# A change to a kernel

A Trainium2 kernel in raw Bass for eight cores. Each change is traced through the code before it is run; then its result is given, and at the end why.

## The inputs

From the reference program:

~~~python
D_MODEL = 1024
BATCH = 1
SEQ = 1024
DEPTH = 1
HEAD_DIM = 64
N_Q_HEADS = 8
N_KV_HEADS = 2
Q_PER_KV = N_Q_HEADS // N_KV_HEADS
ATTN_WIDTH = N_Q_HEADS * HEAD_DIM
KV_WIDTH = N_KV_HEADS * HEAD_DIM
WINDOW = 128
BLOCK = 128
ROPE_THETA = 500000.0
ROT_DIM = HEAD_DIM // 4
POOL_WINDOWS = (2, 4, 8, 16)
N_POOL_GROUPS = len(POOL_WINDOWS)
POOL_WIDTH = D_MODEL - ATTN_WIDTH
POOL_GROUP_WIDTH = POOL_WIDTH // N_POOL_GROUPS
MIX_WIDTH = ATTN_WIDTH + POOL_WIDTH
IN_PROJ_WIDTH = ATTN_WIDTH + 2 * KV_WIDTH + POOL_WIDTH
D_FF = 2816
FFN_RESIDUAL_WEIGHT = 0.5
LN_EPS = 1e-5
DEEPNORM_ALPHA = (2.0 * DEPTH) ** 0.25
DEEPNORM_BETA = (8.0 * DEPTH) ** -0.25
N_SUBLAYERS = 3
ADA_WIDTH = 3 * N_SUBLAYERS * D_MODEL
NEG_INF = -1e30
kernel_name = "hymba_swa_sink_multiscale_pool_macaron_deepnorm_adaln"
_drawn_inputs = setup_inputs
def setup_inputs(seed: int = 0) -> dict:
    key = jax.random.key(seed)
    ks = jax.random.split(key, 24)
    L, D = DEPTH, D_MODEL
    def nrm(k, shape, scale):
        return jax.random.normal(k, shape, jnp.float32) * scale
    v_cols = jnp.ones((IN_PROJ_WIDTH,), jnp.float32).at[
        ATTN_WIDTH + KV_WIDTH:ATTN_WIDTH + 2 * KV_WIDTH].set(DEEPNORM_BETA)
    return {
        "x": nrm(ks[0], (BATCH, SEQ, D), 1.0),
        "c": nrm(ks[1], (BATCH, D), 1.0),
        "w_ada": nrm(ks[2], (L, D, ADA_WIDTH), 0.1 * D ** -0.5),
        "b_ada": nrm(ks[3], (L, ADA_WIDTH), 0.01),
        "ffn1_w1": nrm(ks[4], (L, D, D_FF), D ** -0.5),
        "ffn1_w3": nrm(ks[5], (L, D, D_FF), D ** -0.5),
        "ffn1_w2": nrm(ks[6], (L, D_FF, D), DEEPNORM_BETA * D_FF ** -0.5),
        "ln1_g": 1.0 + nrm(ks[7], (L, D), 0.05),
        "ln1_b": nrm(ks[8], (L, D), 0.05),
        "w_in": nrm(ks[9], (L, D, IN_PROJ_WIDTH), D ** -0.5) * v_cols,
        "b_in": nrm(ks[10], (L, IN_PROJ_WIDTH), 0.01),
        "attn_sinks": nrm(ks[11], (L, N_Q_HEADS), 0.5),
        "w_pool": nrm(ks[12], (L, N_POOL_GROUPS, POOL_GROUP_WIDTH, POOL_GROUP_WIDTH), POOL_GROUP_WIDTH ** -0.5),
        "pool_scale": 1.0 + nrm(ks[13], (L, POOL_WIDTH), 0.1),
        "w_out": nrm(ks[14], (L, MIX_WIDTH, D), DEEPNORM_BETA * MIX_WIDTH ** -0.5),
        "b_out": nrm(ks[15], (L, D), 0.01),
        "ln2_g": 1.0 + nrm(ks[16], (L, D), 0.05),
        "ln2_b": nrm(ks[17], (L, D), 0.05),
        "ffn2_w1": nrm(ks[18], (L, D, D_FF), D ** -0.5),
        "ffn2_w3": nrm(ks[19], (L, D, D_FF), D ** -0.5),
        "ffn2_w2": nrm(ks[20], (L, D_FF, D), DEEPNORM_BETA * D_FF ** -0.5),
        "ln3_g": 1.0 + nrm(ks[21], (L, D), 0.05),
        "ln3_b": nrm(ks[22], (L, D), 0.05),
    }
def setup_inputs(seed=0):
    import zlib
    import numpy as np
    out = dict(_drawn_inputs(seed))
    spreads = {}
    factors = {'b_ada': 8.0, 'b_in': 21.408, 'attn_sinks': 30.059, 'b_out': 7.036}
    for name, (base, spread) in spreads.items():
        noise = np.random.default_rng([zlib.crc32(name.encode()), seed]).standard_normal(out[name].shape)
        drawn = base * np.exp(spread * noise) if base else spread * noise
        out[name] = __import__('jax').numpy.asarray(drawn.astype(out[name].dtype))
    for name, factor in factors.items():
        out[name] = (out[name] * factor).astype(out[name].dtype)
    return out
~~~

## The kernel

This version passes the check below. Parts that the changes do not touch are left out, as marked.

~~~python
import concourse.bass as bass
from concourse import mybir
from contextlib import ExitStack
NCORES = 8
P = 128
D = 1024
S = 1024
KC = D // P
H = 512
FF = 2816
BLOCKS = FF // (2 * P)
HEAD = 64
NH = 8
PER_KV = 4
IN_W = 1280
# ... lines 16 to 18 left out
PREV, OWN = 0, 1
ZA, ZB, ZC = BLOCKS, BLOCKS + 1, BLOCKS + 2
G0 = BLOCKS + 3
PANELS = G0 + BLOCKS
Z_COLS = {ZA: (0, 512), ZB: (512, 512), ZC: (1024, 256)}
Z_K, Z_V, Z_Q = 0, 128, 512
Z_POOL = (256, 384, 1024, 1152)
Z_PREV_W = 768
# ... lines 27 to 33 stand in the diff
LATE = (GT1, GT2, SH2, SC2, SH3, SC3, GT3)
GATES = (GT1, GT2, GT3)
PIECES = EARLY + 2 * len(LATE)
def unit_half(a):
# ... lines 38 to 57 stand in the diff
        order += [("w2", BLOCKS + b)] + ([("w", G0 + b + 5)] if b + 5 < BLOCKS else [])
        if b == BLOCKS - 4:
            order.append(("ada", ADA_END))
# ... lines 61 to 69 stand in the diff
NT = 578
U1, U2P, U2O, U3 = 0, 8, 12, 16
def above(eng, sem, n):
    if n > 0:
        eng.wait_ge(sem, n)
def layer(nc, t, o_out):
    f32, f32r, u32 = mybir.dt.float32, mybir.dt.float32r, mybir.dt.uint32
    ALU, ACT, AX = mybir.AluOpType, mybir.ActivationFunctionType, mybir.AxisListType
    cur = [(nc.sbuf_base + 31) // 32 * 32]
    def at(name, shape, dtype, offset=None):
        size = 4
        for x in shape[1:]:
            size *= x
        if offset is None:
            offset = cur[0]
            cur[0] += (size + 31) // 32 * 32
        return nc.alloc_sbuf_tensor_at(name, shape, dtype, offset=offset)
    raw_at = cur[0]
# ... lines 88 to 94 stand in the diff
    h = [at(f"h{i}", [P, D], f32) for i in range(2)]
    tmp = at("tmp", [P, D], f32)
    turned = tmp.rearrange("p (k n) -> p k n", n=P)
    gate = at("gate", [P, D], f32)
    c_row = at("c_row", [P, D], f32)
    c_one = tmp[0:1, :]
    g3_row, b3_row = (piece[(len(STREAM) - RAW) % RAW][:, i] for i in range(2))
    gated = at("gated", [P, 2, 2 * P], f32)
    halves_turned = (turned[:, 0:KC // 2], turned[:, KC // 2:KC])
    diagonal = (halves_turned, halves_turned, (gated.rearrange("p i (j n) -> p (i j) n", n=P), halves_turned[1]))
    gt_hi = [at(f"gt_hi{i}", [P, 2, P], f32r) for i in range(2)]
    gt_lo = [at(f"gt_lo{i}", [P, 2, P], f32r) for i in range(2)]
    tables = at("tables", [P, NT], f32)
    vec = at("vec", [P, NV], f32)
# ... lines 109 to 114 stand in the diff
    small = at("small", [P, 8 + 2 * 28 + KC], f32)
    warm = small[:, 5:6]
    mean_var, var_eps, half_pow, rstd = small[:, 0:2], small[:, 2:3], small[:, 3:4], small[:, 4:5]
    row_max, neg_max, sink_sh, sink_exp, row_sum, denom, recip = (
# ... lines 119 to 125 left out
    cur[0] = over
# ... lines 127 to 136 left out
    cur[0] = max(cur[0], end)
    assert cur[0] <= nc.sbuf_usable_end, (cur[0], nc.sbuf_usable_end)
    ident = tables[:, T_ID:T_ID + P]
    z = (z_prev, z_own)
    ctx = ExitStack()
    with ctx:
# ... lines 143 to 153 stand in the diff
        x_t, u32_ok, uh_ok, u_ready = sem("x_t"), sem("u32_ok"), sem("uh_ok"), sem("u_ready")
        up_done, silu_ok, g_ok, t_done, gh_ok, gl_ok, down_done = (sem(n) for n in (
            "up_done", "silu_ok", "g_ok", "t_done", "gh_ok", "gl_ok", "down_done"))
        part_done, gated_sum, ln_in, ln_stat, ln_mv, ln_var, ln_rstd, n_ok, nt_done = (sem(n) for n in (
            "part_done", "gated_sum", "ln_in", "ln_stat", "ln_mv", "ln_var", "ln_rstd", "n_ok", "nt_done"))
        z_done, z_ok, rope_part, rope_ok, kt_done, kt_ok, qt_done, qt_ok = (sem(n) for n in (
            "z_done", "z_ok", "rope_part", "rope_ok", "kt_done", "kt_ok", "qt_done", "qt_ok"))
        diff_done, diff_ok, pool_done, pooled_ok = (sem(n) for n in ("diff_done", "diff_ok", "pool_done", "pooled_ok"))
        sink_ok, sc_done, prev_ok, sel_ok, max_ok, neg_ok, sd_ok, exp_ok, den_ok, rec_ok, prob_ok = (sem(n) for n in (
            "sink_ok", "sc_done", "prev_ok", "sel_ok", "max_ok", "neg_ok", "sd_ok", "exp_ok", "den_ok", "rec_ok", "prob_ok"))
        pt_done, pt_ok, pv_done, attn_ok, turned_ok = (sem(n) for n in ("pt_done", "pt_ok", "pv_done", "attn_ok", "turned_ok"))
        res_t, res_ok, keep_ok = sem("res_t"), sem("res_ok"), sem("keep_ok")
        last_in, centred, out_ok, stored = sem("last_in"), sem("centred"), sem("out_ok"), sem("stored")
        UP, TR = 4, 6
# ... lines 168 to 170 left out
        def part_of(cols, bank):
            return ps[:, bank, 0:cols.stop - cols.start]
        NORM_BANKS = ((0, 1), (6, 7), (6, 7), (6, 7))
        RES_BANKS = {1: (6, 7), 2: (0, 1)}
        def step(e):
# ... lines 176 to 182 stand in the diff
                return z_done, {ZA: 2, ZB: 3, ZC: 5}[w]
            return up_done, E2 + w - G0 + 1
        def down_through(e):
            if e < E2 and GATINGS[e][0] == BLOCKS - 1:
                return part_done, PARTS_BEFORE[GATINGS[e][1] + 1]
            return down_done, e + 1 - sum(b == BLOCKS - 1 for b, _ in GATINGS[:e])
        def w2_used(v):
# ... lines 190 to 209 stand in the diff
        def _(sp):
            def load(n):
                kind, x = STREAM[n]
                if n >= RAW:
                    sp.wait_ge(*used(n - RAW))
                dst = raw[n % RAW]
                if kind == "ada":
                    dst, src = piece[n % RAW], t["ada"][x]
                elif kind == "wo":
                    src = t["w_out"][x]
                elif x < BLOCKS:
                    src = t["up"][0, x]
                elif x < G0:
                    src = t["w_in"][:, :, Z_COLS[x][0]:Z_COLS[x][0] + Z_COLS[x][1]]
# ... lines 224 to 253 stand in the diff
            sp.wait_ge(stored, 32)
        @block.gpsimd
        def _(pool):
            pool.memset(ones[:, :], 1.0).then_inc(ones_ok, 1)
            pool.memset(half_pow, -0.5).then_inc(ones_ok, 1)
            def rows(dst, name, landed):
                pool.dma_start(dst, t[name].broadcast_to([P, t[name].shape[1]])).then_inc(landed, 16)
            pool.wait_ge(ada_sum, EARLY * GROUPS)
# ... lines 262 to 272 left out
            pool.wait_ge(*used(len(STREAM) - RAW))
            rows(g3_row, "ln3_g", last_in)
            rows(b3_row, "ln3_b", last_in)
            power(3)
# ... lines 277 to 295 stand in the diff
                    pe.wait_ge(g_ok, e - 1)
                mm = panel_product(bank(e), w, tile, k0, k1, base, first=tile == PREV or f == 1)
                if k1 == KC:
                    mm.then_inc(up_done, 1)
                    return mm
            def gated_transposes(e):
                pe.wait_ge(g_ok, e + 1)
                if e >= 2:
                    pe.wait_ge(gl_ok, e - 1)
                if e in SPREAD_AT:
                    pe.wait_ge(gate_ok, 2 * SPREAD_AT[e][0] + SPREAD_AT[e][1] + 1)
                for j in range(2):
                    mm = pe.transpose(ps[:, TR + e % 2, j * P:(j + 1) * P], gated[:, e % 2, j * P:(j + 1) * P], ident)
                mm.then_inc(t_done, 1)
            def down(e):
# ... lines 311 to 316 stand in the diff
                    out = part_of(cols, at_bank)
                    for j in range(2):
                        pe.matmul(out, gt_hi[e % 2][:, j], w2_hi[s][:, j, cols], start=(i == 0 and j == 0), stop=False)
                        pe.matmul(out, gt_hi[e % 2][:, j], w2_lo[s][:, j, cols], start=False, stop=False)
                        mm = pe.matmul(out, gt_lo[e % 2][:, j], w2_hi[s][:, j, cols], start=False, stop=(last and j == 1))
                    if last:
                        mm.then_inc(part_done, 1)
                if not last:
                    mm.then_inc(down_done, 1)
# ... lines 326 to 329 left out
            def norm_transposes(l, tile):
                for k in range(KC):
                    if k % 4 == 0:
                        pe.wait_ge(n_ok, 2 * l + k // 4 + 1)
                    mm = pe.transpose(ps[:, NORM_BANKS[l][k // 4], k % 4 * P:(k % 4 + 1) * P], h[tile][:, k * P:(k + 1) * P], ident)
                    if k % 4 == 3:
                        mm.then_inc(nt_done, 1)
            def residual_transposes(l):
                for half in range(2):
                    pe.wait_ge(turned_ok, 8 * (l - 1) + 4 * half + 4)
                    for c in range(4):
                        mm = pe.transpose(ps[:, RES_BANKS[l][half], c * P:(c + 1) * P], turned[:, 4 * half + c], ident)
                    mm.then_inc(res_t, 1)
            pe.wait_ge(ones_ok, 2)
            pe.wait_ge(c_in, 16)
            for half in range(2):
                mm = pe.matmul(ps[:, TR + half], ones[0:1, :], c_one[:, half * H:(half + 1) * H], start=True, stop=True)
# ... lines 347 to 373 stand in the diff
            down(E2 - 1)
            pe.wait_ge(g_ok, E2)
            def project(w, tile, out, k0=0, k1=KC, base=None):
                mm = panel_product(ps[:, out, 0:width(w)], w, tile, k0, k1, base, first=tile == PREV or w == ZB)
                if k1 == KC:
                    mm.then_inc(z_done, 1)
            project(ZA, PREV, 4, 0, 6, U2P)
            pe.wait_ge(gl_ok, E2)
# ... lines 382 to 386 left out
            for tile in range(2):
                mm = pe.transpose(ps[:, 2, tile * P:(tile + 1) * P], z[tile][:, Z_K:Z_K + P], ident)
            mm.then_inc(kt_done, 1)
# ... lines 390 to 393 left out
            for c in range(PER_KV):
                mm = pe.transpose(ps[:, 3, c * P:(c + 1) * P], z_own[:, Z_Q + c * P:Z_Q + (c + 1) * P], ident)
            mm.then_inc(qt_done, 1)
            pe.wait_ge(z_ok, 1)
            project(ZC, OWN, 4)
            def out_product(part, ks, first, last):
# ... lines 400 to 406 stand in the diff
                return mm
            def scores(kv):
                rows = slice(kv * HEAD, (kv + 1) * HEAD)
                above(pe, sel_ok, kv)
                for c in range(PER_KV):
                    mm = pe.matmul(ps[:, c // 2, c % 2 * 2 * P:(c % 2 + 1) * 2 * P], q_t[rows, c],
                                   k_t[rows].rearrange("p t n -> p (t n)"), start=True, stop=True)
                mm.then_inc(sc_done, 1)
            def prob_transposes(kv):
                pe.wait_ge(prob_ok, kv + 1)
                for c in range(PER_KV):
                    mm = pe.transpose(ps[:, TR + kv, c * P:(c + 1) * P], probs[:, kv, c], ident)
                mm.then_inc(pt_done, 1)
            def values(kv):
                rows = slice(kv * HEAD, (kv + 1) * HEAD)
                pe.wait_ge(pt_ok, 2 * kv + 2)
                for tile in (OWN, PREV):
                    v = z[tile][:, Z_V + kv * HEAD:Z_V + (kv + 1) * HEAD]
                    mm = pe.matmul(ps[rows, 2], v, pt[:, tile].rearrange("p c n -> p (c n)"), start=(tile == OWN), stop=(tile == PREV))
# ... lines 426 to 472 left out
            gated_transposes(E2 + BLOCKS - 1)
            pe.wait_ge(res_ok, 4)
            spread(2, 1, 1)
            down(E2 + BLOCKS - 1)
        @block.scalar
# ... lines 478 to 489 stand in the diff
                    if v >= 2:
                        act.wait_ge(*w2_used(v - 2))
                act.activation(w2_hi[v % 2][:, j], w2_raw[v % 2][:, j], ACT.Copy).then_inc(w2h_ok, 1)
            def silu(e):
# ... lines 494 to 500 stand in the diff
                    act.wait_ge(*down_through(e - 2))
                src = ps[:, TR + e % 2, 0:2 * P].rearrange("p (j n) -> p j n", j=2)
                act.activation(gt_hi[e % 2][:, :, :], src, ACT.Copy).then_inc(gh_ok, 1)
            def modulate(l):
                sub = 1 + l // 2
                act.wait_ge(coef_ok, 3 * sub)
                for k in range(KC):
                    if k % 4 == 0:
                        act.wait_ge(nt_done, 2 * l + k // 4 + 1)
                    act.activation(tmp[:, k * P:(k + 1) * P], ps[:, NORM_BANKS[l][k // 4], k % 4 * P:(k % 4 + 1) * P], ACT.Identity,
                                   bias=coef[:, sub, 1, k:k + 1], scale=coef[:, sub, 0, k:k + 1]).then_inc(u32_ok, 1)
            def residual(l):
                act.wait_ge(keep_ok, 5)
                act.wait_ge(u_ready, (U2O, U3)[l - 1] + KC // 2)
                for k in range(KC):
                    act.activation(turned[:, k], ps[:, NORM_BANKS[l][k // 4], k % 4 * P:(k % 4 + 1) * P], ACT.Identity,
                                   bias=keep[:, l - 1, 1, k:k + 1], scale=keep[:, l - 1, 0, k:k + 1]).then_inc(turned_ok, 1)
# ... lines 518 to 521 left out
            def diagonals(g, half):
# ... lines 523 to 528 left out
                for c in range(KC // 2):
                    k = unit * KC + KC // 2 * half + c
                    act.activation(diagonal[g][half][:, c], ident, ACT.Copy, scale=mods[:, k:k + 1]).then_inc(diag_ok, 1)
            def gate_store(g, half, bank):
# ... lines 533 to 535 left out
                act.activation(gate[:, half * H:(half + 1) * H], ps[:, bank], ACT.Copy,
                               scale=1.0 if GATES[g] == GT2 else 0.5).then_inc(gate_ok, 1)
            def spread_gate(e):
                if e in SPREAD_AT:
                    gate_store(*SPREAD_AT[e], TR + e % 2)
            def load_table(func):
                act.wait_ge(ones_ok, 2)
                act.activation(warm, ones[:, 0:1], func).then_inc(warm_ok, 1)
# ... lines 544 to 569 stand in the diff
                spread_gate(2 * i + 1)
                silu(2 * i + 1)
                for j in range(2):
                    w2_high(i + 1, j)
                if i == DIAGONALS_IN:
# ... lines 575 to 660 left out
        def _(dve):
            def w2_low(v, j0, j1):
                for j in range(j0, j1):
                    dve.wait_ge(w2h_ok, 2 * v + j + 1)
# ... lines 665 to 671 stand in the diff
                dve.tensor_tensor(gt_lo[e % 2][:, :, :], src, gt_hi[e % 2][:, :, :].bitcast(f32), ALU.subtract).then_inc(gl_ok, 1)
# ... lines 673 to 694 stand in the diff
                dve.scalar_tensor_tensor(y, y, 1.0 if unit in GATES else 0.0, vec[:, V_BADA + b:V_BADA + b + GROUPS],
                                         ALU.add, ALU.add).then_inc(mod_ok, 2)
            def coefs(s):
                a, b = coef[:, s, 0], coef[:, s, 1]
                sh, sc = (mods[:, u * KC:(u + 1) * KC] for u in ((SH2, SC2), (SH3, SC3))[s - 1])
                g, beta = (vec[:, v:v + KC] for v in ((V_G1, V_B1), (V_G2, V_B2))[s - 1])
                dve.wait_ge(mod_ok, 2 * pieces_of((SC2, SC3)[s - 1]))
                dve.scalar_tensor_tensor(a, sc, 1.0, g, ALU.add, ALU.mult).then_inc(coef_ok, 1)
                dve.scalar_tensor_tensor(b, sc, 1.0, beta, ALU.add, ALU.mult).then_inc(coef_ok, 1)
                dve.wait_ge(coef_ok, 3 * s - 1)
                dve.tensor_tensor(b, b, sh, ALU.add).then_inc(coef_ok, 1)
            def keep_coefs(l):
                g, beta = (vec[:, v:v + KC] for v in ((V_G1, V_B1), (V_G2, V_B2))[l - 1])
                dve.tensor_scalar(keep[:, l - 1, 0], g, ALPHA, None, ALU.mult).then_inc(keep_ok, 1)
                if l == 2:
                    dve.tensor_scalar(keep[:, 1, 1], beta, ALPHA, None, ALU.mult).then_inc(keep_ok, 1)
                    return
                bias = small[:, 64:64 + KC]
                dve.wait_ge(mod_ok, 2 * pieces_of(GT2))
# ... lines 714 to 725 stand in the diff
                    x_h, x_l = u_hi[:, tile, 2 * pair:2 * pair + 2], u_lo[:, tile, 2 * pair:2 * pair + 2]
                    dve.wait_ge(u32_ok, KC * (l + 1) + 2 * pair + 2)
                    dve.tensor_copy(x_h, u).then_inc(uh_ok, 1)
                    dve.wait_ge(uh_ok, KC + KC // 2 * l + pair + 1)
                    dve.tensor_tensor(x_l, u, x_h.bitcast(f32), ALU.subtract).then_inc(u_ready, 1)
            def norm_stats(l):
                x = h[0] if l == 0 else h[1]
                dve.wait_ge(gate_ok, (2, 2, 4, 6)[l])
                dve.wait_ge(u_ready, (U2P, U2O, U3, U3 + KC // 2)[l])
                before = PARTS_BEFORE[l]
                for i, (cols, bank) in enumerate(PARTS[l]):
                    dve.wait_ge(part_done, before + i + 1)
                    dve.tensor_tensor(tmp[:, cols], part_of(cols, bank), gate[:, cols], ALU.mult).then_inc(gated_sum, 1)
                    dve.wait_ge(gated_sum, before + i + 1)
                    if l >= 2:
                        dve.wait_ge(res_ok, 2 * (l - 2) + cols.start // H + 1)
                        dve.tensor_tensor(x[:, cols], tmp[:, cols], h[0][:, cols], ALU.add).then_inc(ln_in, 1)
                    else:
                        dve.scalar_tensor_tensor(x[:, cols], x[:, cols], ALPHA, tmp[:, cols], ALU.mult, ALU.add).then_inc(ln_in, 1)
# ... lines 745 to 749 left out
                dve.tensor_scalar(var_eps, mean_var[:, 1:2], EPS, None, ALU.add).then_inc(ln_var, 1)
            def normalise(l):
                x = h[0] if l == 0 else h[1]
                dve.wait_ge(ln_rstd, l + 1)
# ... lines 754 to 787 stand in the diff
                gated_low(2 * i)
                for a in sums_in(i - 1)[1]:
                    ada_store(a)
                for a, g in sums[n // 4:n - n // 3]:
# ... lines 792 to 797 left out
                w2_low(i + 1, 0, 2)
            e = E2 - 4
            gate_product(e)
            low_part(dve, BLOCKS - 1, 0, 4)
# ... lines 802 to 808 stand in the diff
            dve.wait_ge(sinks_in, 16)
            dve.tensor_scalar(neg_sinks, sinks[:, 0:NH], -1.0, None, ALU.mult).then_inc(sink_ok, 1)
# ... lines 811 to 817 stand in the diff
            low_part(dve, ZA, 0, 2)
            gate_product(e + 3)
            normalise(0)
            low_part(dve, ZA, 2, 3)
            gated_low(e + 3)
# ... lines 823 to 829 stand in the diff
            def z_store(n):
                w, tile = ((ZA, PREV), (ZA, OWN), (ZB, OWN), (ZC, PREV), (ZC, OWN))[n]
                c0, cn = Z_COLS[w]
                dve.wait_ge(z_done, n + 1)
# ... lines 834 to 836 left out
                dve.tensor_tensor(z[tile][:, to:to + cn], ps[:, z_bank[n], 0:cn], b_in[:, c0:c0 + cn], ALU.add).then_inc(z_ok, 1)
# ... lines 838 to 934 left out
    tables = np.zeros((P, NT), np.float32)
# ... lines 936 to 947 left out
        c0 = T_ROPE + 2 * rot * tile
# ... lines 949 to 968 left out
    ada = v["w_ada"].T.reshape(9, KC, P, D)
    early = [np.concatenate([ada[u, 2 * q:2 * q + 2] for u in (SC1, SH1)]) for q in range(EARLY)]
    late = [ada[unit, GROUPS * half:GROUPS * (half + 1)] for unit, half in map(unit_half, range(EARLY, PIECES))]
    up, down = [], []
    for f in ("ffn1", "ffn2"):
        w1, w3 = (v[f + n].reshape(D, BLOCKS, 2 * P) for n in ("_w1", "_w3"))
        up.append(np.concatenate([w1, w3], axis=2).reshape(KC, P, BLOCKS, H).transpose(2, 1, 0, 3))
# ... lines 976 to 990 left out
    for core in range(NCORES):
        rows = np.stack([x[core - 1] if core else np.zeros_like(x[0]), x[core]])
        tables, window = _tables(core)
# ... lines 994 to 1000 left out
~~~

## The check

Each version is built for the chip and then run in the instruction-level simulator with its race detector on. The run must end, and the outputs must be finite and agree with the reference within bounds. A version can fail by a data race, a semaphore race, a deadlock, NaN or inf, wrong values, a read of memory that it has not written, or a refusal by the build. The simulator fills memory that was never written with NaN and refuses most reads of bytes that still belong to an earlier tile.

## Change 1, to the kernel above

~~~diff
--- before.py
+++ after.py
@@ -27,7 +27,9 @@
 GATINGS = [(b, tile) for b in range(BLOCKS - 2) for tile in (PREV, OWN)]
 GATINGS += [(b, tile) for tile in (PREV, OWN) for b in (BLOCKS - 2, BLOCKS - 1)]
 E2 = len(GATINGS)
-BUSY = range(1, BLOCKS - 2)
+FIRST = 3
+STAGES = KC
+BUSY = range(FIRST, BLOCKS - 2)
 GROUPS = H // P
 EARLY = 4
 SH1, SC1, GT1, SH2, SC2, GT2, SH3, SC3, GT3 = range(9)
@@ -38,20 +40,21 @@
     return LATE[(a - EARLY) // 2], (a - EARLY) % 2
 def pieces_of(unit):
     return EARLY + 2 * (LATE.index(unit) + 1)
-ADA_AHEAD = {2: (4,), 3: (5,), 4: (6, 7), 5: (8,), 6: (9, 10), 7: (11,), 8: (12, 13)}
-SUMS_IN = {2: 4, 3: 6, 4: 6, 5: 6, 6: 6, 7: 6, 8: 6}
-ADA_LAST, ADA_MIX, ADA_END = 14, (15, 16), 17
+ADA_AHEAD = {3: (4,), 4: (5, 6), 5: (7,), 6: (8, 9), 7: (10,), 8: (11, 12)}
+SUMS_IN = {3: 6, 4: 6, 5: 6, 6: 6, 7: 6, 8: 6}
+ADA_LAST, ADA_MIX, ADA_END = (13, 14), (15, 16), 17
 def sums_in(b):
     before, through = (sum(n for x, n in SUMS_IN.items() if x < b + y) for y in (0, 1))
     return [(EARLY + n // GROUPS, n % GROUPS) for n in range(before, through)], range(EARLY + before // GROUPS, EARLY + through // GROUPS)
-DIAGONALS_IN = 4
-SPREAD_AT = {11: (0, 0), 12: (0, 1)}
+DIAGONALS_IN = 6
+SPREAD_AT = {15: (0, 0), 16: (0, 1)}
 def stream():
-    order = [("ada", 0), ("ada", 1), ("ada", 2), ("w", 0), ("ada", 3), ("w", 1), ("w2", 0), ("w", 2), ("w2", 1)]
-    for b in BUSY:
+    order = [("w2", 1), ("w", FIRST), ("w2", 2)]
+    for b in range(FIRST - 1, BLOCKS - 2):
         ahead = [("ada", a) for a in ADA_AHEAD.get(b + 1, ())]
         order += ahead[:1] + [("w2", b + 1), ("w", b + 2)] + ahead[1:]
-    order += [("ada", ADA_LAST), ("w", ZA), ("w2", BLOCKS - 1), ("w", ZB), ("w", ZC)] + [("ada", a) for a in ADA_MIX]
+    order += [("ada", a) for a in ADA_LAST]
+    order += [("w", ZA), ("w2", BLOCKS - 1), ("w", ZB), ("w", ZC)] + [("ada", a) for a in ADA_MIX]
     order += [("wo", 0), ("wo", 1)] + [("w", w) for w in range(G0, G0 + 3)] + [("w2", BLOCKS), ("w2", BLOCKS + 1)]
     order += [("w", G0 + b) for b in range(3, 7)]
     for b in range(2, BLOCKS):
@@ -61,9 +64,8 @@
     return order
 RAW, HIGH = 6, 2
 ORDER = stream()
-STREAM = [what for what in ORDER if what[0] != "w2"]
+STREAM = [("stage", k) for k in range(STAGES)] + [what for what in ORDER if what[0] != "w2"]
 PLACE = {what: n for n, what in enumerate(STREAM)}
-QUARTERED = 6
 V_BADA, V_G1, V_B1, V_G2, V_B2, V_BOUT, V_PS = 0, 72, 80, 88, 96, 104, 112
 NV = 116
 T_ID, T_OWN, T_OWN_T, T_PREV_T, T_ROPE, T_FLAG, T_NEG = 0, 128, 256, 384, 512, 576, 577
@@ -88,7 +90,12 @@
     raw = [at(f"raw{s}", [P, KC, H], f32) for s in range(RAW)]
     piece = [at(f"piece{s}", [P, GROUPS, D], f32, raw_at + s * KC * H * 4) for s in range(RAW)]
     low = [at(f"low{s}", [P, KC, H], f32r, raw_at + s * KC * H * 4) for s in range(RAW)]
+    high_at = cur[0]
     high = [at(f"high{s}", [P, KC, H], f32r) for s in range(HIGH)]
+    s_ada = [at(f"s_ada{s}", [P, 2, D], f32, raw_at + s * KC * H * 4) for s in range(RAW)]
+    s_raw = [at(f"s_raw{s}", [P, FIRST, H], f32, raw_at + s * KC * H * 4 + 2 * D * 4) for s in range(RAW)]
+    s_low = [at(f"s_low{s}", [P, FIRST, H], f32r, raw_at + s * KC * H * 4 + 2 * D * 4) for s in range(RAW)]
+    s_high = [at(f"s_high{j}", [P, FIRST, H], f32r, high_at + j * 4 * H * 4) for j in range(2 * HIGH)]
     mixed = at("mixed", [P, KC, P], f32, cur[0])
     u_hi = at("u_hi", [P, 2, KC, P], f32r)
     u_lo = at("u_lo", [P, 2, KC, P], f32r)
@@ -109,6 +116,7 @@
     ones = at("ones", [P, P], f32)
     mods = at("mods", [P, 9 * KC], f32)
     coef = at("coef", [P, 3, 2, KC], f32)
+    base1 = at("base1", [P, 2, KC], f32)
     keep = at("keep", [P, 2, 2, KC], f32)
     sinks = at("sinks", [P, 2 * NH], f32)
     stats = at("stats", [P, 18], f32)
@@ -143,11 +151,13 @@
         ps = ctx.enter_context(nc.psum_tensor("ps", [P, 8, H], f32))
         def sem(name):
             return ctx.enter_context(nc.semaphore(name))
-        raw_in = [[sem(f"raw_in{s}_{q}") for q in range(GROUPS)] for s in range(RAW)]
+        raw_in = [sem(f"raw_in{s}") for s in range(RAW)]
+        s_w_in = [sem(f"s_w_in{s}") for s in range(RAW)]
         w2_in = [sem(f"w2_in{s}") for s in range(2)]
         vec_in, c_in, tables_in, x_in, sinks_in, mix_in = (sem(n) for n in ("vec_in", "c_in", "tables_in", "x_in", "sinks_in", "mix_in"))
         ones_ok, c_ok, warm_ok, c_spread = sem("ones_ok"), sem("c_ok"), sem("warm_ok"), sem("c_spread")
         high_ok, low_ok = sem("high_ok"), sem("low_ok")
+        base_ok, s_high_ok, s_low_ok, stage_done = sem("base_ok"), sem("s_high_ok"), sem("s_low_ok"), sem("stage_done")
         w2h_ok, w2l_ok = sem("w2h_ok"), sem("w2l_ok")
         ada_sum, mod_ok, coef_ok = sem("ada_sum"), sem("mod_ok"), sem("coef_ok")
         diag_ok, spread_done, gate_ok = sem("diag_ok"), sem("spread_done"), sem("gate_ok")
@@ -176,7 +186,11 @@
             if e < E2:
                 return 0, GATINGS[e][0], GATINGS[e][1], GATINGS[e][0]
             return 1, e - E2, OWN, G0 + e - E2
+        def bank(e):
+            return ps[:, e if e < 2 * FIRST else UP + e % 2]
         def panel_used(w):
+            if w == FIRST - HIGH:
+                return stage_done, 2 * HIGH + 2
             if w < BLOCKS:
                 return up_done, GATINGS.index((w, OWN)) + 1
             if w < G0:
@@ -190,20 +204,23 @@
             return down_through(GATINGS.index((v, OWN)) if v < BLOCKS else E2 + v - BLOCKS)
         def used(n):
             kind, x = STREAM[n]
+            if kind == "stage":
+                return (stage_done, x + 1) if x < STAGES - 1 else (up_done, 2 * FIRST)
             return {"w": panel_used(x), "wo": (part_done, PARTS_BEFORE[2] + 1 + 2 * x), "ada": (ada_sum, GROUPS * (x + 1))}[kind]
-        def landed(eng, n, q):
-            if n < QUARTERED:
-                eng.wait_ge(raw_in[n % RAW][q], 16 * (n // RAW + 1))
-            else:
-                eng.wait_ge(raw_in[n % RAW][0], 16 * (n // RAW + 1))
+        def landed(eng, n):
+            eng.wait_ge(raw_in[n % RAW], 16 * (n // RAW + 1))
+        def high_of(w):
+            return high[(w + 1) % HIGH]
+        def parts_ready(w, q):
+            return 4 * (w - FIRST) + q + 1
         def width(w):
             return Z_COLS[w][1] if w in Z_COLS else H
         def low_part(eng, w, q0, q1):
             s = PLACE["w", w] % RAW
             for q in range(q0, q1):
-                eng.wait_ge(high_ok, 4 * w + q + 1)
+                eng.wait_ge(high_ok, parts_ready(w, q))
                 k, n = slice(2 * q, 2 * q + 2), width(w)
-                eng.tensor_tensor(low[s][:, k, 0:n], raw[s][:, k, 0:n], high[w % HIGH][:, k, 0:n].bitcast(f32),
+                eng.tensor_tensor(low[s][:, k, 0:n], raw[s][:, k, 0:n], high_of(w)[:, k, 0:n].bitcast(f32),
                                   ALU.subtract).then_inc(low_ok, 1)
         block = ctx.enter_context(nc.Block())
         @block.sync
@@ -224,30 +241,39 @@
                     dst = dst[:, :, 0:width(x)]
                 else:
                     src = t["up"][1, x - G0]
-                if n < QUARTERED:
-                    rows = src.shape[1] // GROUPS
-                    for q in range(GROUPS):
-                        part = slice(q * rows, (q + 1) * rows)
-                        sp.dma_start(dst[:, part], src[:, part]).then_inc(raw_in[n % RAW][q], 16)
-                else:
-                    sp.dma_start(dst[:, :, :], src).then_inc(raw_in[n % RAW][0], 16)
+                sp.dma_start(dst[:, :, :], src).then_inc(raw_in[n % RAW], 16)
             def load_w2(v):
                 if v == BLOCKS:
                     sp.wait_ge(pv_done, 2)
                 elif v >= 2 and v != BLOCKS + 1:
                     sp.wait_ge(*w2_used(v - 2))
                 sp.dma_start(w2_raw[v % 2][:, :, :], t["down"][v // BLOCKS, v % BLOCKS]).then_inc(w2_in[v % 2], 16)
+            def stage_ada(k):
+                if k >= RAW:
+                    sp.wait_ge(ada_sum, 2 * (k - RAW) + 2)
+                groups = slice(k % 2, GROUPS, 2)
+                sp.dma_start(s_ada[k % RAW][:, :, :], t["ada"][k // 2][:, groups]).then_inc(raw_in[k % RAW], 16)
+            def stage_panels(k):
+                if k >= RAW:
+                    sp.wait_ge(stage_done, k - RAW + 1)
+                sp.dma_start(s_raw[k % RAW][:, :, :], t["up"][0, 0:FIRST, :, k].rearrange("b p n -> p b n")).then_inc(s_w_in[k % RAW], 16)
             sp.dma_start(c_one, t["c"]).then_inc(c_in, 16)
+            stage_ada(0)
+            sp.dma_start(vec[:, :], t["vec"]).then_inc(vec_in, 16)
+            sp.dma_start(tables[:, :], t["tables"]).then_inc(tables_in, 16)
+            for tile in range(2):
+                sp.dma_start(h[tile][:, :], t["x_rows"][tile]).then_inc(x_in, 16)
+            for k in range(STAGES):
+                if k + 1 < STAGES:
+                    stage_ada(k + 1)
+                else:
+                    load_w2(0)
+                stage_panels(k)
             for kind, x in ORDER:
                 if kind == "w2":
                     load_w2(x)
-                    continue
-                load(PLACE[kind, x])
-                if (kind, x) == ("ada", 0):
-                    sp.dma_start(vec[:, :], t["vec"]).then_inc(vec_in, 16)
-                    sp.dma_start(tables[:, :], t["tables"]).then_inc(tables_in, 16)
-                    for tile in range(2):
-                        sp.dma_start(h[tile][:, :], t["x_rows"][tile]).then_inc(x_in, 16)
+                else:
+                    load(PLACE[kind, x])
             for half, cols in enumerate(halves):
                 sp.wait_ge(out_ok, half + 1)
                 sp.dma_start(o_out[:, cols], h[1][:, cols]).then_inc(stored, 16)
@@ -277,19 +303,17 @@
         @block.tensor
         def _(pe):
             def panel_product(out, w, tile, k0, k1, base=None, per=2, first=False, last=KC - 1):
-                hs, ls, n = w % HIGH, PLACE["w", w] % RAW, width(w)
+                w_h, w_l, n = high_of(w), low[PLACE["w", w] % RAW], width(w)
                 for k in range(k0, k1):
                     if k % 2 == 0 and first:
-                        pe.wait_ge(low_ok, 4 * w + k // 2 + 1)
+                        pe.wait_ge(low_ok, parts_ready(w, k // 2))
                     if base is not None and k % per == 0:
                         pe.wait_ge(u_ready, base + k // per + 1)
                     x_h, x_l = u_hi[:, tile, k], u_lo[:, tile, k]
-                    pe.matmul(out, x_h, high[hs][:, k, 0:n], start=(k == 0), stop=False)
-                    pe.matmul(out, x_h, low[ls][:, k, 0:n], start=False, stop=False)
-                    mm = pe.matmul(out, x_l, high[hs][:, k, 0:n], start=False, stop=(k == last))
+                    pe.matmul(out, x_h, w_h[:, k, 0:n], start=(k == 0), stop=False)
+                    pe.matmul(out, x_h, w_l[:, k, 0:n], start=False, stop=False)
+                    mm = pe.matmul(out, x_l, w_h[:, k, 0:n], start=False, stop=(k == last))
                 return mm
-            def bank(e):
-                return ps[:, UP + e % 2]
             def up(e, k0=0, k1=KC, base=None):
                 f, i, tile, w = step(e)
                 if k0 == 0 and e >= 2:
@@ -311,6 +335,8 @@
                 f, i, tile, w = step(e)
                 v = BLOCKS * f + i
                 s, last = v % 2, i == BLOCKS - 1
+                if e < 2:
+                    pe.wait_ge(g_ok, 2 * e + 2)
                 pe.wait_ge(gl_ok, e + 1)
                 pe.wait_ge(w2l_ok, 2 * v + 2)
                 for cols, at_bank in PARTS[tile if f == 0 else 3]:
@@ -347,27 +373,51 @@
             mm.then_inc(c_spread, 1)
             pe.wait_ge(tables_in, 16)
             pe.wait_ge(x_in, 32)
-            for k in range(KC):
-                for tile in range(2):
-                    n = k % 2 * 2 + tile
-                    mm = pe.transpose(ps[:, k // 2, n * P:(n + 1) * P], h[tile][:, k * P:(k + 1) * P], ident)
-                if k % 2 == 1:
-                    mm.then_inc(x_t, 1)
-            for q in range(EARLY):
-                for tile in range(2):
-                    mm = panel_product(bank(tile), 0, tile, 2 * q, 2 * q + 2, U1, per=1, first=tile == PREV)
-                    if q == EARLY - 1:
-                        mm.then_inc(up_done, 1)
-            gated_transposes(0)
-            for e in range(2, E2):
+            def x_transposes(pair):
+                if pair >= 2:
+                    pe.wait_ge(uh_ok, 2 * pair - 2)
+                for k in (2 * pair, 2 * pair + 1):
+                    for tile in range(2):
+                        c0 = k % 2 * 2 * P + tile * P
+                        mm = pe.transpose(ps[:, TR + pair % 2, c0:c0 + P], h[tile][:, k * P:(k + 1) * P], ident)
+                mm.then_inc(x_t, 1)
+            def stage(k, e):
+                s, j, p, tile = k % RAW, k % (2 * HIGH), e // 2, e % 2
+                x_h, x_l = u_hi[:, tile, k], u_lo[:, tile, k]
+                pe.matmul(ps[:, e], x_h, s_high[j][:, p], start=(k == 0), stop=False)
+                pe.matmul(ps[:, e], x_h, s_low[s][:, p], start=False, stop=False)
+                return pe.matmul(ps[:, e], x_l, s_high[j][:, p], start=False, stop=(k == STAGES - 1))
+            pe.wait_ge(c_ok, 1)
+            for pair in range(2):
+                x_transposes(pair)
+            for k in range(STAGES - 1):
+                pe.wait_ge(u_ready, k + 1)
+                pe.wait_ge(s_low_ok, k + 1)
+                for e in range(2 * FIRST):
+                    mm = stage(k, e)
+                mm.then_inc(stage_done, 1)
+                if k in (1, 3):
+                    x_transposes(2 + k // 2)
+            pe.wait_ge(u_ready, STAGES)
+            pe.wait_ge(s_low_ok, STAGES)
+            for e in range(2 * FIRST):
+                mm = stage(STAGES - 1, e)
+                mm.then_inc(up_done, 1)
+                if e in (2, 3):
+                    gated_transposes(e - 2)
+            for e in range(2 * FIRST - 2):
+                down(e)
+                if e + 2 < 2 * FIRST - 1:
+                    gated_transposes(e + 2)
+            for e in range(2 * FIRST, E2):
                 up(e, 0, 4)
                 gated_transposes(e - 1)
                 if e in SPREAD_AT:
                     pe.wait_ge(gl_ok, e - 1)
                     spread(*SPREAD_AT[e], TR + e % 2)
                 up(e, 4, KC)
-                if e == 2:
-                    down(0)
+                if e == 2 * FIRST:
+                    down(e - 2)
                 down(e - 1)
             gated_transposes(E2 - 1)
             norm_transposes(0, PREV)
@@ -400,7 +450,7 @@
                 cols, out = part[0], part_of(*part)
                 j = cols.start // H
                 n = PLACE["wo", j]
-                landed(pe, n, 0)
+                landed(pe, n)
                 for k in ks:
                     mm = pe.matmul(out, mixed[:, k], raw[n % RAW][:, k, cols.start - j * H:cols.stop - j * H],
                                    start=(first and k == ks[0]), stop=(last and k == ks[-1]))
@@ -478,12 +528,12 @@
         def _(act):
             def high_part(w, q0, q1):
                 n, width_w = PLACE["w", w], width(w)
-                if w >= HIGH and q0 == 0:
+                if q0 == 0:
                     act.wait_ge(*panel_used(w - HIGH))
                 for q in range(q0, q1):
-                    landed(act, n, q)
+                    landed(act, n)
                     k = slice(2 * q, 2 * q + 2)
-                    act.activation(high[w % HIGH][:, k, 0:width_w], raw[n % RAW][:, k, 0:width_w], ACT.Copy).then_inc(high_ok, 1)
+                    act.activation(high_of(w)[:, k, 0:width_w], raw[n % RAW][:, k, 0:width_w], ACT.Copy).then_inc(high_ok, 1)
             def w2_high(v, j):
                 if j == 0:
                     act.wait_ge(w2_in[v % 2], 16 * (v // 2 + 1))
@@ -494,7 +544,7 @@
                 act.wait_ge(up_done, e + 1)
                 if e >= 2:
                     act.wait_ge(t_done, e - 1)
-                act.activation(gated[:, e % 2], ps[:, UP + e % 2, 0:2 * P], ACT.Silu).then_inc(silu_ok, 1)
+                act.activation(gated[:, e % 2], bank(e)[:, 0:2 * P], ACT.Silu).then_inc(silu_ok, 1)
             def gated_high(e):
                 act.wait_ge(t_done, e + 1)
                 if e >= 2:
@@ -544,26 +594,48 @@
             load_table(ACT.Silu)
             act.wait_ge(c_spread, 1)
             act.activation(c_row[:, :], ps[:, TR:TR + 2].rearrange("p b n -> p (b n)"), ACT.Silu).then_inc(c_ok, 1)
-            for q in range(EARLY):
-                act.wait_ge(mod_ok, 2 * (q + 1))
-                act.wait_ge(x_t, q + 1)
-                above(act, u_ready, 2 * q - 2)
-                for k in (2 * q, 2 * q + 1):
-                    act.activation(tmp[:, k % 4 * 2 * P:(k % 4 + 1) * 2 * P], ps[:, q, k % 2 * 2 * P:(k % 2 + 1) * 2 * P], ACT.Identity,
-                                   bias=coef[:, 0, 1, k:k + 1], scale=coef[:, 0, 0, k:k + 1]).then_inc(u32_ok, 1)
-                if q == 2:
-                    high_part(0, 0, 4)
-            high_part(1, 0, 4)
+            def first_input(k):
+                u = tmp[:, k % 4 * 2 * P:(k % 4 + 1) * 2 * P]
+                x = ps[:, TR + k % 4 // 2, k % 2 * 2 * P:(k % 2 + 1) * 2 * P]
+                act.wait_ge(mod_ok, k + 1)
+                act.wait_ge(x_t, k // 2 + 1)
+                above(act, u_ready, k - 3)
+                act.activation(u, x, ACT.Identity, bias=coef[:, 0, 1, k:k + 1], scale=coef[:, 0, 0, k:k + 1]).then_inc(u32_ok, 1)
+                act.activation(u_hi[:, :, k], x.rearrange("p (t n) -> p t n", t=2), ACT.Identity,
+                               bias=coef[:, 0, 1, k:k + 1], scale=coef[:, 0, 0, k:k + 1]).then_inc(uh_ok, 1)
+            def stage_high(k):
+                act.wait_ge(s_w_in[k % RAW], 16 * (k // RAW + 1))
+                above(act, stage_done, k - 2 * HIGH + 1)
+                act.activation(s_high[k % (2 * HIGH)][:, :, :], s_raw[k % RAW][:, :, :], ACT.Copy).then_inc(s_high_ok, 1)
+            for k in range(STAGES):
+                first_input(k)
+                if k == STAGES - 1:
+                    for j in range(2):
+                        w2_high(0, j)
+                stage_high(k)
             silu(0)
             silu(1)
             gated_high(0)
-            for j in range(2):
-                w2_high(0, j)
+            silu(2)
             gated_high(1)
+            silu(3)
             for j in range(2):
                 w2_high(1, j)
+            gated_high(2)
+            silu(4)
+            high_part(FIRST, 0, 2)
+            gated_high(3)
+            silu(5)
+            high_part(FIRST, 2, 4)
+            gated_high(4)
+            for j in range(2):
+                w2_high(2, j)
+            gated_high(5)
             for i in BUSY:
                 silu(2 * i)
+                if i == FIRST:
+                    for j in range(2):
+                        w2_high(i, j)
                 high_part(i + 1, 0, 2)
                 gated_high(2 * i)
                 high_part(i + 1, 2, 4)
@@ -665,7 +737,7 @@
                     dve.tensor_tensor(w2_lo[v % 2][:, j], w2_raw[v % 2][:, j], w2_hi[v % 2][:, j].bitcast(f32), ALU.subtract).then_inc(w2l_ok, 1)
             def gate_product(e):
                 dve.wait_ge(silu_ok, e + 1)
-                dve.tensor_tensor(gated[:, e % 2], gated[:, e % 2], ps[:, UP + e % 2, 2 * P:4 * P], ALU.mult).then_inc(g_ok, 1)
+                dve.tensor_tensor(gated[:, e % 2], gated[:, e % 2], bank(e)[:, 2 * P:4 * P], ALU.mult).then_inc(g_ok, 1)
             def gated_low(e):
                 dve.wait_ge(gh_ok, e + 1)
                 src = ps[:, TR + e % 2, 0:2 * P].rearrange("p (j n) -> p j n", j=2)
@@ -673,22 +745,13 @@
             def ada(a, g0=0, g1=GROUPS):
                 n = PLACE["ada", a]
                 for g in range(g0, g1):
-                    if a < EARLY:
-                        out = coef[:, 0, g // 2, 2 * a + g % 2:2 * a + g % 2 + 1]
-                    else:
-                        k = unit_half(a)[0] * KC + GROUPS * unit_half(a)[1] + g
-                        out = mods[:, k:k + 1]
-                    landed(dve, n, g)
+                    k = unit_half(a)[0] * KC + GROUPS * unit_half(a)[1] + g
+                    out = mods[:, k:k + 1]
+                    landed(dve, n)
                     row = piece[n % RAW][:, g]
                     dve.scalar_tensor_tensor(row, row, 1.0, c_row[:, :], ALU.mult, ALU.mult, accum_out=out).then_inc(ada_sum, 1)
             def ada_store(a):
                 dve.wait_ge(ada_sum, GROUPS * (a + 1))
-                if a < EARLY:
-                    for x, (unit, plus) in enumerate(((SC1, 1.0), (SH1, 0.0))):
-                        b = V_BADA + unit * KC + 2 * a
-                        y = coef[:, 0, x, 2 * a:2 * a + 2]
-                        dve.scalar_tensor_tensor(y, y, plus, vec[:, b:b + 2], ALU.add, ALU.add).then_inc(mod_ok, 1)
-                    return
                 unit, half = unit_half(a)
                 b = unit * KC + GROUPS * half
                 y = mods[:, b:b + GROUPS]
@@ -714,12 +777,30 @@
                 dve.tensor_tensor(bias, mods[:, GT2 * KC:(GT2 + 1) * KC], vec[:, V_BOUT:V_BOUT + KC], ALU.mult).then_inc(keep_ok, 1)
                 dve.wait_ge(keep_ok, 4)
                 dve.scalar_tensor_tensor(keep[:, 0, 1], beta, ALPHA, bias, ALU.mult, ALU.add).then_inc(keep_ok, 1)
-            def first_input(k):
+            def stage_sums(k):
+                dve.wait_ge(raw_in[k % RAW], 16 * (k // RAW + 1))
+                for x in range(2):
+                    row = s_ada[k % RAW][:, x]
+                    dve.scalar_tensor_tensor(row, row, 1.0, c_row[:, :], ALU.mult, ALU.mult,
+                                             accum_out=coef[:, 0, x, k:k + 1]).then_inc(ada_sum, 1)
+                if k == 0:
+                    dve.wait_ge(vec_in, 16)
+                    for x, (unit, plus) in enumerate(((SC1, 1.0), (SH1, 0.0))):
+                        b = V_BADA + unit * KC
+                        dve.tensor_scalar(base1[:, x], vec[:, b:b + KC], plus, None, ALU.add).then_inc(base_ok, 1)
+                    dve.wait_ge(base_ok, 2)
+                y = coef[:, 0, :, k]
+                dve.wait_ge(ada_sum, 2 * (k + 1))
+                dve.tensor_tensor(y, y, base1[:, :, k], ALU.add).then_inc(mod_ok, 1)
+            def first_low(k):
                 u = tmp[:, k % 4 * 2 * P:(k % 4 + 1) * 2 * P].rearrange("p (t n) -> p t n", t=2)
                 dve.wait_ge(u32_ok, k + 1)
-                dve.tensor_copy(u_hi[:, :, k], u).then_inc(uh_ok, 1)
                 dve.wait_ge(uh_ok, k + 1)
                 dve.tensor_tensor(u_lo[:, :, k], u, u_hi[:, :, k].bitcast(f32), ALU.subtract).then_inc(u_ready, 1)
+            def stage_low(k):
+                dve.wait_ge(s_high_ok, k + 1)
+                dve.tensor_tensor(s_low[k % RAW][:, :, :], s_raw[k % RAW][:, :, :], s_high[k % (2 * HIGH)][:, :, :].bitcast(f32),
+                                  ALU.subtract).then_inc(s_low_ok, 1)
             def input_parts(l, tile):
                 for pair in range(KC // 2):
                     u = tmp[:, 2 * pair * P:(2 * pair + 2) * P].rearrange("p (k n) -> p k n", k=2)
@@ -754,34 +835,37 @@
                 for cols in halves:
                     dve.tensor_scalar(x[:, cols], x[:, cols], mean_var[:, 0:1], rstd, ALU.subtract, ALU.mult).then_inc(n_ok, 1)
             dve.wait_ge(c_ok, 1)
-            ada(0)
-            dve.wait_ge(vec_in, 16)
-            ada_store(0)
-            for q in (1, 2):
-                ada(q, 0, 2)
-                first_input(2 * q - 2)
-                first_input(2 * q - 1)
-                ada(q, 2, 4)
-                ada_store(q)
-            first_input(4)
-            first_input(5)
-            low_part(dve, 0, 0, 4)
-            ada(3)
-            ada_store(3)
-            first_input(6)
-            first_input(7)
-            low_part(dve, 1, 0, 2)
+            stage_sums(0)
+            stage_sums(1)
+            for k in range(STAGES):
+                first_low(k)
+                if k == STAGES - 1:
+                    w2_low(0, 0, 2)
+                stage_low(k)
+                if k + 2 < STAGES:
+                    stage_sums(k + 2)
             gate_product(0)
-            low_part(dve, 1, 2, 4)
             gate_product(1)
             gated_low(0)
-            w2_low(0, 0, 2)
+            gate_product(2)
             gated_low(1)
+            gate_product(3)
             w2_low(1, 0, 2)
+            gated_low(2)
+            gate_product(4)
+            low_part(dve, FIRST, 0, 2)
+            gated_low(3)
+            gate_product(5)
+            low_part(dve, FIRST, 2, 4)
+            gated_low(4)
+            w2_low(2, 0, 2)
+            gated_low(5)
             for i in BUSY:
                 sums = sums_in(i)[0]
                 n = len(sums)
                 gate_product(2 * i)
+                if i == FIRST:
+                    w2_low(i, 0, 2)
                 low_part(dve, i + 1, 0, 2)
                 for a, g in sums[:n // 4]:
                     ada(a, g, g + 1)
@@ -802,7 +886,7 @@
             gated_low(e)
             for a in sums_in(BLOCKS - 3)[1]:
                 ada_store(a)
-            ada(ADA_LAST, 0, 2)
+            ada(ADA_LAST[0], 0, 3)
             coefs(1)
             keep_coefs(2)
             keep_coefs(1)
@@ -811,7 +895,8 @@
             gate_product(e + 1)
             w2_low(BLOCKS - 1, 0, 2)
             gated_low(e + 1)
-            ada(ADA_LAST, 2, 4)
+            ada(ADA_LAST[0], 3, 4)
+            ada(ADA_LAST[1], 0, 4)
             gate_product(e + 2)
             norm_stats(0)
             gated_low(e + 2)
@@ -823,7 +908,8 @@
             low_part(dve, ZA, 3, 4)
             input_parts(0, PREV)
             norm_stats(1)
-            ada_store(ADA_LAST)
+            for a in ADA_LAST:
+                ada_store(a)
             normalise(1)
             low_part(dve, ZB, 0, 1)
             z_bank = (4, 0, 1, 5, 4)
~~~

### Trace

1. Hunks in order.
- Constants: FIRST=3, STAGES=8, BUSY becomes 3..8, with new ADA_AHEAD, SUMS_IN, ADA_LAST, DIAGONALS_IN and SPREAD_AT.
- stream(): panels 0..2 and ada 0..3 leave; STREAM gets eight "stage" entries in front.
- SBUF: s_ada, s_raw and s_low overlay the raw slots, s_high overlays high, and base1 is new (64 bytes).
- Semaphores: raw_in is one per slot; s_w_in, base_ok, s_high_ok, s_low_ok and stage_done are new.
- bank(e), panel_used, used, landed, high_of and parts_ready change.
- SP gets stage_ada and stage_panels. PE gets staged matmuls into banks 0..5, x transposes in 6 and 7, and a wait on g_ok in down.
- ACT gets first_input and stage_high. DVE gets stage_sums, first_low and stage_low. Both get new prologues and tails.

2. Sources. Is each staged byte the right one? Early piece q holds SC1 2q, SC1 2q+1, SH1 2q, SH1 2q+1. `slice(k % 2, GROUPS, 2)` of piece k//2 gives SC1 k and SH1 k, for x=0 and x=1 of coef. `t["up"][0, 0:FIRST, :, k]` is [3, P, H], turned to [P, 3, H], matching s_raw. base1 adds 1.0 for SC1 and 0.0 for SH1, as the removed ada_store did. Values agree.

3. Bytes in a slot. A slot is 16384 bytes; s_ada takes 0..8191 and s_raw 8192..14335. s_high[j] takes 6144 bytes at j*8192, so j=0,1 lie in high[0] and j=2,3 in high[1]. No two overlap.

4. Slot reuse. stage_ada(6) waits `ada_sum, 2 * (k - RAW) + 2` = 2, so stage_sums(0) is complete. stage_panels(6) waits stage_done 1, panels(7) waits 2. The first streamed load, n=8 (w3, slot 2), waits used(2) = stage_done 3; n=12 waits 7; n=13 waits up_done 6. Stage k's matmuls need u_ready k+1, hence its sums, so the ada bytes are free as well. raw_in[0] reaches 16, 32, 48 for n=0, 6, 12, each DMA issued after the earlier one was waited for. s_w_in[0] likewise. No partial count of two DMAs can satisfy a wait.

5. High reuse. stage_high(4) waits stage_done 1, stage_high(7) waits 4. high_part(3) writes high[(3+1)%2]=high[0], last used by stages 4 and 5; panel_used(1) gives stage_done 6, exactly both. high_part(4) writes high[1] after panel_used(2) = up_done 6, all stages. high_part(5) waits up_done 8, panel 3's OWN product. Z and G panels keep slot parity w, w-2. parts_ready starts at 1 for w=3, matching the first increments of high_ok and low_ok.

6. Input path. The c broadcast sits in banks 6 and 7; does x_transposes overwrite it early? `pe.wait_ge(c_ok, 1)` closes that. Pair 2 (bank 6) waits uh_ok 2, after both ACT reads of k=0,1; pair 3 waits 4. ACT then reads the other bank. tmp slot k%4: k=4 waits u_ready 1, k=7 waits 4. first_low waits both u32_ok and uh_ok. The eight ACT increments of uh_ok finish before input_parts, whose base KC still fits. PE's waits for 2 and 4 see ACT increments only. ACT may read PSUM and write SBUF as f32r.

7. Counts. mod_ok gets 8 from the stages, as four pieces times two before; ada_sum gets 16 = EARLY*GROUPS. u_ready ends at 8 = U2P. base1 is read after `base_ok, 2`; y is read after ada_sum 2(k+1), which covers the same-engine read that the Trainium skill's VectorE page warns about.

8. PSUM at the join. Stage e fills bank e. down(0) waits g_ok 2, down(1) waits 4. The PARTS table is left out, but norm_transposes(0) writes banks 0,1 before the last OWN down, so PREV sums must be in 0,1 and OWN outside them; UP and TR hold 4..7, leaving 2,3. g_ok 2 frees 0,1 and g_ok 4 frees 2,3, from ACT too because gate_product follows silu. up(6) into bank 4 waits g_ok 5, up(7) into 5 waits 6. gated_transposes(0) into 6 follows u_ready 8, so x reads are over. The PSUM page makes same-bank engine overlap an error; all pairs here are ordered.

9. Could the prologue lock up? PE: stage 7 e=0..2, T0, e=3, T1, e=4,5, down0, T2, down1, T3, down2, T4, down3, then up6 half, T5, up6, down4, down5. ACT: silu(2) needs t_done 1; silu(3) needs t_done 2 and up_done 4; gated_high(2) needs T2 and down_done 1; silu(4) needs T2. DVE: gate_product(3) precedes anything needing down(1), whose g_ok 4 is thus reached. down(2) needs w2l_ok 4, from w2 1, loaded with no wait. SP's w2 2 waits down_done 2, after w3 is issued. w2 3 waits down_done 4; down(3) needs gated_low(3), behind high_part(3), whose panel is in. w2_high(2) needs down_done 2. down(5) uses w2 2, whose low part is before gated_low(5). Every edge points back.

10. Steady stream. The order is n=8 w3, 9 ada4, 10 w4, 11 ada5, 12 w5, 13 ada6, 14 ada7, 15 w6, 16 ada8, 17 w7, 18 ada9, 19 ada10, 20 w8, 21 ada11, 22 w9, 23 ada12, 24 w10, 25 ada13, 26 ada14, 27 ZA. w6 needs ada_sum 20 (block 3), w7 24 (block 4), w8 32 (block 5), w9 36 (block 6), w10 40 (block 6), ZA 48 (block 8); each precedes its use. ada12 waits up_done 16, met before block 8's gate. w2 3 is handled by the added `if i == FIRST` on both ACT and DVE; w2 4 follows at block end with down_done 6. Length is 46, so g3_row uses slot 40%6=4, held by G0+6 and never reloaded.

11. Gate timing and tail. The 36 sums cover ada4..12; ada5 and ada6 are stored in block 5. Diagonals in block 6 need GT1, pieces 4 and 5. spread at 15 and 16 keeps the parity and block spacing of 11 and 12; the even ACT call is left out. Before coefs(1), mod_ok is 8+18=26 against 24 needed. ada 13 and 14 are summed, then both stored, giving 30. wo0 waits ada_sum 60, reached by `ada(ADA_LAST[1], 0, 4)`.

12. Does used() fail, since its dict builds all entries? panel_used takes 0..24 without error; "stage" returns earlier. PLACE is never asked for w<3. The pool's hidden row targets cannot be checked; its threshold of 16 keeps its meaning of all early sums done.

13. Weighing: no fault was found. The riskiest new access is down(0) and down(1) accumulating in banks that still held up products, closed by `pe.wait_ge(g_ok, 2 * e + 2)`. Next is high[0] over s_high, closed by stage_done 6. Left-out lines keep some doubt. The forecast is a pass.

Verdict before the run: it passes the check (chance of passing: 87 in 100).

### Result

The version passed the check. It also gave the right result on a Trainium2 chip.

## Why change 1 passed

A near version failed with a data race:

~~~text
PsumBankConflict: PSUM bank conflict (core 0): Activation READ(ps) and the earlier PE WRITE(ps) both use PSUM bank 6, partitions 0-31, and nothing orders them: the earlier instruction is PE instruction #6 and engine Activation is only synchronized with PE instructions through #4.
Prior Instruction I-313 :  PE Matmult out=[dt.float32@ps_set+3456:[[4096, 128], [1, 128]]] in=[dt.float32@tables_104_set:[[578, 128], [1, 128]], dt.float32@h1_95_set+128:[[1024, 128], [1, 128]]] start_tensor_calc=True stop_tensor_calc=True is_transpose=True tile_size=(128, 128) tile_position=(0, 0)  update:S[x_t]++1
[cut]
~~~

From that version to this one (the hunks that bear on the fault; 4 others are left out):

~~~diff
--- before.py
+++ after.py
@@ -374,10 +374,11 @@
             pe.wait_ge(tables_in, 16)
             pe.wait_ge(x_in, 32)
-            def x_transposes(k):
-                if k >= 4:
-                    pe.wait_ge(uh_ok, k - 3)
-                for tile in range(2):
-                    c0 = k % 2 * 2 * P + tile * P
-                    mm = pe.transpose(ps[:, TR + k % 4 // 2, c0:c0 + P], h[tile][:, k * P:(k + 1) * P], ident)
+            def x_transposes(pair):
+                if pair >= 2:
+                    pe.wait_ge(uh_ok, 2 * pair - 2)
+                for k in (2 * pair, 2 * pair + 1):
+                    for tile in range(2):
+                        c0 = k % 2 * 2 * P + tile * P
+                        mm = pe.transpose(ps[:, TR + pair % 2, c0:c0 + P], h[tile][:, k * P:(k + 1) * P], ident)
                 mm.then_inc(x_t, 1)
             def stage(k, e):
@@ -388,6 +389,6 @@
                 return pe.matmul(ps[:, e], x_l, s_high[j][:, p], start=False, stop=(k == STAGES - 1))
             pe.wait_ge(c_ok, 1)
-            for k in range(4):
-                x_transposes(k)
+            for pair in range(2):
+                x_transposes(pair)
             for k in range(STAGES - 1):
                 pe.wait_ge(u_ready, k + 1)
@@ -396,6 +397,6 @@
                     mm = stage(k, e)
                 mm.then_inc(stage_done, 1)
-                if k + 4 < STAGES:
-                    x_transposes(k + 4)
+                if k in (1, 3):
+                    x_transposes(2 + k // 2)
             pe.wait_ge(u_ready, STAGES)
             pe.wait_ge(s_low_ok, STAGES)
@@ -598,5 +599,5 @@
                 x = ps[:, TR + k % 4 // 2, k % 2 * 2 * P:(k % 2 + 1) * 2 * P]
                 act.wait_ge(mod_ok, k + 1)
-                act.wait_ge(x_t, k + 1)
+                act.wait_ge(x_t, k // 2 + 1)
                 above(act, u_ready, k - 3)
                 act.activation(u, x, ACT.Identity, bias=coef[:, 0, 1, k:k + 1], scale=coef[:, 0, 0, k:k + 1]).then_inc(u32_ok, 1)
~~~

The easiest place to break is the shared PSUM bank of the x transposes. Pair 0 (k=0 and 1, both tiles) fills bank 6 and pair 1 fills bank 7. `first_input` then reads the bank on ACT.

The deciding rule is in the PSUM page and the message: two engines may not touch the same bank and quadrant unordered, even at different columns.

The near version did `mm.then_inc(x_t, 1)` after every k, and ACT waited `x_t, k + 1`. For k=0 that covered the two c broadcasts and the two transposes of k=0, PE instructions through #4. The k=1 transposes, #5 and #6, still wrote bank 6. The message names #6: offset 3456 = 6*512 + 384, reading `h1` from column 128, which is k=1, tile 1.

Here one increment follows all four transposes, and ACT waits `act.wait_ge(x_t, k // 2 + 1)`. Matmuls complete in program order, so the whole pair is in place before ACT reads. For reuse, pair 2 waits `uh_ok` 2 and pair 3 waits 4. By then both ACT reads of each k in the old pair are done.

By the trace's inference about `PARTS`, the down sums take over banks 0 to 3 from the staged products, behind `pe.wait_ge(g_ok, 2 * e + 2)`. The hunks shown do not touch that line, and no run shows it removed (not run).

The trace in hindsight. The forecast was right. Step 6 came nearest: it closed the reuse side with `uh_ok` 2 and 4 and the c broadcast with `c_ok`. It never quoted the `x_t` wait or tested whether ACT could read k=0 while k=1 was being written to the same bank, the fault of the near version. Step 8 covered that only by "all pairs here are ordered". Recounted, one remark is false: step 1 gives both ACT and DVE new tails, but the diff changes the tail of DVE only; on ACT it changes the helpers, the prologue and the first pass of the block loop. Nothing in the forecast rests on it, and the other steps hold. Step 8's placing of PREV sums in banks 0,1 and OWN sums in 2,3 is an inference, because `PARTS` is left out; step 12 leaves the pool's row targets open. The simulator pass settles those doubts for the checker. The correct result on the chip was obtained separately.

To carry over. When a producer fills one PSUM bank in several pieces for another engine, check that the reader's semaphore count covers the last write to the same bank and quadrants, not only the columns it reads, and that the next fill of them waits for the last read.
